# Two-layer modulated transformer with feed-forward blocks and a three-branch gated mixer

A Trainium2 kernel in Tile, and a series of changes to it. Each change is traced through the code, then its result is given.

Each of the two layers runs a feed-forward block, a mixer (pooling, indexed attention and HGRN branches) and a second feed-forward block over 512 tokens of width 1024, with the residual stream resident in the `xt` tiles. Matrix products are written as units: `split` or `split_rows` turns raw weights into high and low float32r parts, and `mm3` accumulates three products per block into a PSUM bank. `Pace` keeps estimated clocks per engine, and `pace.tick` advances generator tasks such as `ada`, `indexer` and `hgrn_head` between the main products. Most working tiles share tag `w` of `wp`, with 75 slots; the weight parts that `split` makes rotate through three `hi` and three `lo` buffers in `hp`. Tile derives all semaphores from the order in which the code writes the accesses, and `keep_in_program_order` pins chosen instructions.

## The inputs

The reference program's inputs, by name, type and shape:

~~~text
x: float32 [1, 512, 1024]
c: float32 [1, 1024]
w_ada: float32 [2, 1024, 9216]
b_ada: float32 [2, 9216]
ln_g: float32 [2, 3, 1024]
ln_b: float32 [2, 3, 1024]
ffn_w_in: float32 [2, 2, 1024, 5632]
ffn_w_out: float32 [2, 2, 2816, 1024]
mix_w_in: float32 [2, 1024, 6728]
pool_w: float32 [2, 4, 64, 64]
pool_scale: float32 [2, 256]
rel_bias: float32 [32, 4]
hgrn_lb: float32 [2, 512]
hgrn_norm_g: float32 [2, 512]
w_branch: float32 [2, 1024, 1024]
w_out: float32 [2, 1024, 1024]
~~~

## The kernel

This version passes the check below. Parts that the changes do not touch are left out, as marked.

~~~python
import math
from contextlib import ExitStack
import numpy as np
import concourse.bass as bass
import concourse.tile as tile
from concourse import mybir
from concourse._compat import with_exitstack
F32 = mybir.dt.float32
F32R = mybir.dt.float32r
U8 = mybir.dt.uint8
AF = mybir.ActivationFunctionType
ALU = mybir.AluOpType
AX = mybir.AxisListType
P = 128
D = 1024
T = 512
DEPTH = 2
DFF = 2816
KT = D // P
NTOK = T // P
NFF = DFF // P
NH = 4
IH = 8
SLOTS = 75
ALPHA = (2 * DEPTH) ** 0.25
LN_EPS = 1e-5
RMS_EPS = 1e-6
KEY_MAX = 1.0 - 1e-6
IDX_SCALE = (64 ** -0.5) * (8 ** -0.5)
TOPK = 128
HALVES = (slice(0, 64), slice(64, 128))
ADA_EVERY = 17000.0
NEG = -1e30
FAR = -3.0e38
MARK = -3.4e38
BW = 640
C_A, C_Q, C_V, C_QI, C_KI, C_HQ, C_HF, C_HI, C_HG, C_G = 0, 256, 768, 1024, 1536, 1608, 2120, 2632, 3144, 3656
K_ID, K_SUM, K_CM, K_RS, K_RC, K_IW, K_OH = 0, 128, 256, 768, 1280, 1312, 1314
K_MK = K_OH + BW
K_END = K_MK + P + 2 * 256
def shape_constants():
    k = np.zeros((P, K_END), np.float32)
    p = np.arange(P)
    k[:, K_ID:K_ID + P] = np.eye(P)
    k[:, K_SUM:K_SUM + P] = p[:, None] % 32 == p[None, :] % 32
    k[:, K_CM + 384:K_CM + 512] = np.where(p[None, :] <= p[:, None], 0.0, FAR)
    k[:, K_RS:K_RS + T] = (np.arange(T) % 8 != 0)[None, :]
    for g, w in enumerate((2, 4, 8, 16)):
        r = slice(64 * (g % 2), 64 * (g % 2) + 64)
        k[r, K_RC + 16 * (g // 2):K_RC + 16 * (g // 2) + 16] = 1.0 / np.minimum(np.arange(1, 17), w)
        k[r, K_IW + g // 2] = 1.0 / w
# ... lines 52 to 59 left out
    for n, w in enumerate((8, 16)):
        right = p[(p // w) % 2 == 1]
        lv = (p[:, None] // (2 * w) == right[None, :] // (2 * w)) & ((p[:, None] // w) % 2 == 0)
        m[:, P + 256 * n:P + 256 * (n + 1)] = np.tile(lv, (1, 4))
    return k
class Task:
    def __init__(self, gen, t):
        self.gen, self.t, self.want, self.done = gen, t, None, False
class Pace:
    SLACK = {"V": 2500.0, "S": 2500.0, "G": 4000.0}
    MARGIN = 700.0
    def __init__(self, tc):
        self.tc = tc
        self.clk = {"PE": 0.0, "V": 0.0, "S": 0.0, "G": 0.0}
        self.tasks, self.cur, self.free, self.ticks = [], None, 4, 0
    def cost(self, e, op, n, f32):
        if e == "PE":
            return 147.0 if op == "transpose" else (4.0 * n if f32 else max(n, 256)) / 2.4
        if e == "V":
            return 65.0 + n / (1.92 if op in ("tensor_scalar", "tensor_copy") else 0.96)
        if e == "S":
            return 190.0 + n / 1.4
        return 90.0 + n * (1.0 if op == "tensor_scalar" else 2.2)
    def op(self, e, name, aps, f32, ins):
        n = max(math.prod(a.shape[1:]) for a in aps)
        t0 = self.cur.t if self.cur else self.clk["PE"]
        end = max(self.clk[e], t0) + self.cost(e, name, n, f32)
        self.clk[e] = end
        if self.cur:
            self.cur.t = end + 100.0
            if e == "PE":
                self.tc.keep_in_program_order(ins)
    def spawn(self, gen, delay=0.0):
        task = Task(gen, self.clk["PE"] + delay)
        self.tasks.append(task)
        return task
    def ready(self, task):
        if task.want == "PE":
            return self.clk["PE"] >= task.t + self.MARGIN
        if task.want == "bank":
            return self.free > 0
        if task.want is None:
            return True
        if task.want == "tick":
            return self.ticks > task.seen
        if callable(task.want):
            return task.want()
        return self.clk[task.want] <= self.clk["PE"] + self.SLACK[task.want]
    def step(self, task):
        self.cur = task
        try:
            task.want, task.seen = next(task.gen), self.ticks
        except StopIteration:
            task.done = True
            self.tasks.remove(task)
        self.cur = None
    def tick(self):
        if self.cur is None:
            self.ticks += 1
            for task in list(self.tasks):
                while not task.done and self.ready(task):
                    self.step(task)
    def join(self, *tasks):
        while not all(t.done for t in tasks):
            self.tick()
            if not all(t.done for t in tasks):
                self.clk["PE"] += 200.0
class Paced:
    def __init__(self, pace, eng, name):
        self.pace, self.eng, self.name = pace, eng, name
    def __getattr__(self, op):
        f = getattr(self.eng, op)
        def call(*a, **k):
            ins = f(*a, **k)
            if op != "dma_start":
                out = [k["out"] if "out" in k else a[0]]
                if self.name != "PE":
                    out += [v for v in (*a, *k.values()) if hasattr(v, "shape")]
                self.pace.op(self.name, op, out, self.name == "PE" and a[1].dtype == F32, ins)
            return ins
        return call
@with_exitstack
def kernel_body(
    ctx: ExitStack,
    tc: tile.TileContext,
    x: bass.AP,
    c: bass.AP,
    w_ada: bass.AP,
# ... lines 148 to 155 left out
    rel_bias: bass.AP,
    hgrn_lb: bass.AP,
    hgrn_norm_g: bass.AP,
    w_branch: bass.AP,
    w_out: bass.AP,
    consts: bass.AP,
    out: bass.AP,
):
    nc = tc.nc
    pace = Pace(tc)
    V, S, G, PE = (Paced(pace, e, n) for e, n in ((nc.vector, "V"), (nc.scalar, "S"), (nc.gpsimd, "G"), (nc.tensor, "PE")))
    cp = ctx.enter_context(tc.tile_pool(name="cp", bufs=1))
    wp = ctx.enter_context(tc.tile_pool(name="wp", bufs=SLOTS))
    rp = ctx.enter_context(tc.tile_pool(name="rp", bufs=2))
    hp = ctx.enter_context(tc.tile_pool(name="hp", bufs=3))
    sp = ctx.enter_context(tc.tile_pool(name="sp", bufs=8))
    mp = ctx.enter_context(tc.tile_pool(name="mp", bufs=2))
    pm = ctx.enter_context(tc.tile_pool(name="pm", bufs=4, space=bass.MemoryType.PSUM))
    pq = ctx.enter_context(tc.tile_pool(name="pq", bufs=4, space=bass.MemoryType.PSUM))
    dp = ctx.enter_context(tc.tile_pool(name="dp", bufs=1, space=bass.MemoryType.DRAM))
    def slot(name, dt=F32):
        return wp.tile([P, T], dt, name=name, tag="w")
    def bank(name):
        return pm.tile([P, 512], F32, name=name, tag="mm")
    def sbank(name):
        return pq.tile([P, 512], F32, name=name, tag="sm")
    def claim(name):
        while pace.free == 0:
            yield "bank"
        pace.free -= 1
        return sbank(name)
    def drop():
        pace.free += 1
    def small(w, name):
        return sp.tile([P, w], F32, name=name, tag="s%d" % w)
    kc = cp.tile([P, K_OH], F32, name="kc")
    nc.sync.dma_start(kc[:, 0:K_CM], consts[:, 0:K_CM])
    ident = kc[:, K_ID:K_ID + P]
    cm = kc[:, K_CM:K_CM + T]
    rs_mask = kc[:, K_RS:K_RS + T]
    mk = cp.tile([P, P + 512], U8, name="mk")
    mhalf = cp.tile([P, 4], F32, name="mhalf")
    V.memset(mhalf, -0.5)
    ones = cp.tile([P, 1], F32, name="ones")
    V.memset(ones, 1.0)
    def load_masks():
        nc.sync.dma_start(kc[:, K_CM:K_OH], consts[:, K_CM:K_OH])
        for o in (0, 320):
            mf = slot("mf")
            nc.sync.dma_start(mf[:, 0:320], consts[:, K_MK + o:K_MK + o + 320])
            G.tensor_copy(mk[:, o:o + 320], mf[:, 0:320])
    def rows_T(srcs, n, dst):
        r = slot("rows")
        o = 0
        for ap, m in srcs:
            nc.sync.dma_start(r[o:o + m, 0:P], ap)
            o += m
        def turn():
            ps = sbank("ps_rows")
            PE.transpose(ps[:, 0:n], r[0:n, 0:P], ident[0:n, 0:n])
            tc.keep_in_program_order(V.tensor_copy(dst, ps[:, 0:n]))
        return turn
    condT = cp.tile([P, 8], F32, name="condT")
    rows_T([(c.rearrange("o (r p) -> (o r) p", p=P), 8)], 8, condT)()
    S.activation(condT, condT, AF.Silu)
    badaT = cp.tile([P, 144], F32, name="badaT")
    parT = cp.tile([P, 20], F32, name="parT")
    psT, ngT, lbT = parT[:, 0:4], parT[:, 4:12], parT[:, 12:20]
    def early_params():
        turns = [rows_T([(b_ada[l:l + 1].rearrange("l (r p) -> (l r) p", p=P), 72)], 72, badaT[:, 72 * l:72 * l + 72])
                 for l in range(DEPTH)]
        turns.append(rows_T([(pool_scale.rearrange("l (r p) -> (l r) p", p=P), 4),
                (hgrn_norm_g.rearrange("l (r p) -> (l r) p", p=P), 8),
                (hgrn_lb.rearrange("l (r p) -> (l r) p", p=P), 8)], 20, parT))
        return turns
    modT = {}
    def load_raw(src, k, w, name):
        r = rp.tile([P, k, w], F32, name=name, tag="raw")
        nc.sync.dma_start(r, src.rearrange("(k p) c -> p k c", p=P))
        return r
    def ada_chunk(l, j, q, red):
        acc = slot("ada_acc")
        c0 = j * 3072 + q * 512
        raw = []
        def load():
            k = len(raw)
            if k < KT:
                raw.append(slot("ada_raw"))
                tc.keep_in_program_order(nc.sync.dma_start(raw[k], w_ada[l, k * P:k * P + P, c0:c0 + 512]))
        for k in range(3):
            load()
        t = pace.clk["PE"] + 3000.0
        yield lambda: pace.clk["PE"] >= t
        for k in range(KT):
            load()
            yield "V"
            if k == 0:
                V.tensor_scalar(acc, raw[k], condT[:, 0:1], None, op0=ALU.mult)
            else:
                V.scalar_tensor_tensor(acc, raw[k], condT[:, k:k + 1], acc, op0=ALU.mult, op1=ALU.add)
        tr = slot("ada_tr")
        V.transpose(tr, acc)
        yield "V"
        V.tensor_reduce(red, tr.rearrange("p (b c) -> p b c", c=32), axis=AX.X, op=ALU.add)
    def ada_sum(l, j, q0, n, red):
        if (l, j) not in modT:
            modT[l, j] = mp.tile([P, 24], F32, name="modT", tag="modT", bufs=4)
        pace.cur.t += 14000.0
        yield "PE"
        ps = yield from claim("ps_ada")
# ... lines 266 to 268 left out
        for g in range(4):
            r = slice(32 * g, 32 * g + 32)
            V.tensor_tensor(modT[l, j][r, q0 * 4:(q0 + n) * 4], sums[r, g], badaT[r, o:o + 4 * n], op=ALU.add)
        drop()
    def gate_bc(l, j):
        g = small(8, "gt")
        V.tensor_scalar(g, modT[l, j][:, 16:24], 0.5, 0.5, op0=ALU.mult, op1=ALU.add)
        yield "PE"
        ps = yield from claim("ps_gt")
        PE.transpose(ps[0:8, 0:P], g, ident)
        row = mp.tile([8, P], F32, name="grow", tag="grow")
        S.activation(row, ps[0:8, 0:P], AF.Copy)
        drop()
        d = dp.tile([1, D], F32, name="gd_%d_%d" % (l, j))
        G.dma_start(d.rearrange("o (r p) -> (o r) p", p=P), row)
        gate_d[l, j] = d
    gate_d, ada_t, ada_at = {}, {}, [0.0]
    def ada(l, j, qs):
        red = mp.tile([P, 64], F32, name="red", tag="red")
        q0 = qs[0]
        for q in qs:
            yield lambda: pace.clk["PE"] >= ada_at[0]
            ada_at[0] = pace.clk["PE"] + ADA_EVERY
            yield from ada_chunk(l, j, q, red[:, (q - q0) * 16:(q - q0) * 16 + 16])
            if q in (3, 5):
                yield from ada_sum(l, j, q0, q + 1 - q0, red)
                q0 = 4
        yield from gate_bc(l, j)
    def bcast(row, name):
        res = []
        for h in range(2):
            b = slot(name)
            nc.sync.dma_start(b, row[:, h * 512:h * 512 + 512].broadcast_to([P, 512]))
            res.append(b)
        return res
    def split(src, shape):
        hi = hp.tile(shape, F32R, name="whi", tag="hi")
        lo = hp.tile(shape, F32R, name="wlo", tag="lo")
        S.activation(hi, src, AF.Copy)
        V.tensor_tensor(lo, src, hi.bitcast(F32), op=ALU.subtract)
        return hi, lo
    def split_slot(src, name):
        hi, lo = slot(name + "h", F32R), slot(name + "l", F32R)
        S.activation(hi, src, AF.Copy)
        V.tensor_tensor(lo, src, hi.bitcast(F32), op=ALU.subtract)
        return hi, lo
    def split_rows(src):
        return tuple(zip(*(split_slot(src[:, i], "wk") for i in range(2))))
    def row(w, i, cs):
        return w[i][:, cs] if isinstance(w, tuple) else w[:, i, cs]
    def mm3(ps, st, mv, first, last):
        (sh, sl), (mh, ml) = st, mv
        PE.matmul(ps, sh, mh, start=first, stop=False)
        PE.matmul(ps, sh, ml, start=False, stop=False)
        PE.matmul(ps, sl, mh, start=False, stop=last)
        pace.tick()
    def proj_T(wt, xs, ps, k0=0, nk=KT, tok=slice(0, T)):
        for k in range(k0, k0 + nk):
            mm3(ps, (wt[0][:, k], wt[1][:, k]), (xs[k][0][:, tok], xs[k][1][:, tok]), k == k0, k == k0 + nk - 1)
    def once(f):
        got = []
        def get():
            if not got:
                got.append(f())
            return got[0]
        return get
    def col_units(Wd, c0, n, fns, w=256, raw=None):
        for o in range(0, n, w):
            r = (lambda: raw) if raw is not None else once(lambda o=o: load_raw(Wd[:, c0 + o:c0 + o + min(w, n - o)], KT, min(w, n - o), "raw"))
            for u in range(0, min(w, n - o), P):
                cw = min(P, n - o - u)
                yield (lambda r=r, u=u, cw=cw: split(r()[:, :, u:u + cw], [P, KT, cw])), fns[(o + u) // P]
    def row_units(pairs, nk, Wd, n, w, consume, tail=4):
        for dh in range(n):
            ps, held = [], []
            for k0 in range(0, nk, 4):
                kn = min(4, nk - k0)
                r = once(lambda k0=k0, kn=kn, dh=dh: load_raw(Wd[k0 * P:(k0 + kn) * P, dh * w:dh * w + w], kn, w, "raw_d"))
                for o in range(0, kn, 2):
                    def mm(wt, kb=k0 + o, dh=dh, ps=ps, held=held):
                        if not ps:
                            ps += [bank("ps_d") for _ in range(NTOK)]
                        held.append((kb, wt))
                        if nk - tail <= kb < nk - 2:
                            return
                        for t in range(NTOK):
                            tt = slice(t * P, t * P + P)
                            for kb_, (hi, lo) in held:
                                for i in range(2):
                                    ah, al = pairs[kb_ + i]
                                    mm3(ps[t][:, 0:w], (ah[:, tt], al[:, tt]), (row(hi, i, slice(0, w)), row(lo, i, slice(0, w))), kb_ + i == 0, kb_ + i == nk - 1)
                            if kb == nk - 2:
                                consume(dh, t, ps[t])
                        held.clear()
                    kept = n > 1 and dh == n - 1 and k0 + o >= nk - tail
                    yield (lambda r=r, o=o, kept=kept: split_rows(r()[:, o:o + 2]) if kept else split(r()[:, o:o + 2], [P, 2, w])), mm
    xt = [[None, None] for _ in range(NTOK)]
    def load_x(q):
        for t in range(NTOK):
            if q % 2 == 0:
                xt[t][q // 2] = slot("x")
            c0 = q % 2 * 256
            tc.keep_in_program_order(nc.sync.dma_start(xt[t][q // 2][:, c0:c0 + 256], x[0, t * P:t * P + P, q * 256:q * 256 + 256]))
    modT[0, 0] = mp.tile([P, 24], F32, name="modT", tag="modT", bufs=4)
    gb0 = cp.tile([P, 8], F32, name="gb0")
    raw0 = {}
    def pairs0(a):
        return a.rearrange("p (n c) -> p n c", n=2)
    def load_first(q):
        for k in range(KT):
            raw0[q, k] = slot("ada0")
            tc.keep_in_program_order(nc.sync.dma_start(pairs0(raw0[q, k]),
                                                       pairs0(w_ada[0, k * P:k * P + P, 0:2 * D])[:, :, 256 * q:256 * q + 256]))
    def ada_first(q):
        pin = tc.keep_in_program_order
        acc = slot("ada_acc")
        def chain():
            for k in range(KT):
                pin(V.tensor_scalar(acc, raw0[q, k], condT[:, k:k + 1], None, op0=ALU.mult) if k == 0 else
                    V.scalar_tensor_tensor(acc, raw0[q, k], condT[:, k:k + 1], acc, op0=ALU.mult, op1=ALU.add))
        def finish():
            ps, mod = sbank("ps_ada"), modT[0, 0]
            for r in range(4):
                pin(PE.matmul(ps[:, r:r + 1], acc[:, r * P:r * P + P], ones, start=True, stop=True))
            pin(V.tensor_tensor(pairs0(mod[:, 0:16])[:, :, 2 * q:2 * q + 2], pairs0(ps[:, 0:4]),
                                pairs0(badaT[:, 0:16])[:, :, 2 * q:2 * q + 2], op=ALU.add))
            pin(V.tensor_scalar(gb0[:, 2 * q:2 * q + 2], mod[:, 8 + 2 * q:10 + 2 * q], 1.0, None, op0=ALU.add))
        return chain, finish
    load_first(0)
    param_turns = early_params()
    lnT = cp.tile([P, 96], F32, name="lnT")
    omlb = cp.tile([P, 8], F32, name="omlb")
    def late_params():
        load_masks()
        rows_T([(ln_g.rearrange("l j (r p) -> (l j r) p", p=P), 48), (ln_b.rearrange("l j (r p) -> (l j r) p", p=P), 48)], 96, lnT)()
        pin = tc.keep_in_program_order
        mx, e, sm = small(4, "lbm"), small(8, "lbe"), small(4, "lbs")
        pin(V.tensor_tensor(mx, lbT[:, 0:4], lbT[:, 4:8], op=ALU.max))
        for l in range(DEPTH):
            pin(V.tensor_tensor(e[:, 4 * l:4 * l + 4], lbT[:, 4 * l:4 * l + 4], mx, op=ALU.subtract))
        pin(S.activation(e, e, AF.Exp))
        pin(V.tensor_tensor(sm, e[:, 0:4], e[:, 4:8], op=ALU.add))
        pin(V.reciprocal(sm, sm))
        for l in range(DEPTH):
            pin(V.tensor_tensor(e[:, 4 * l:4 * l + 4], e[:, 4 * l:4 * l + 4], sm, op=ALU.mult))
        pin(V.tensor_tensor(sm, e[:, 0:4], e[:, 4:8], op=ALU.add))
        pin(V.tensor_tensor(omlb[:, 4:8], sm, e[:, 0:4], op=ALU.subtract))
        pin(V.tensor_tensor(omlb[:, 0:4], e[:, 0:4], e[:, 0:4], op=ALU.subtract))
        pin(V.tensor_scalar(omlb, omlb, -1.0, 1.0, op0=ALU.mult, op1=ALU.add))
    bias_r = dp.tile([NH, BW], F32, name="bias_r")
    bias_d = dp.tile([NH, P * BW], F32, name="bias_d")
    def make_bias():
        oh = [slot("oh"), slot("oh2")]
        nc.sync.dma_start(oh[0][0:32, :], consts[0:32, K_OH:K_OH + 512])
        nc.sync.dma_start(oh[1][0:32, 0:P], consts[0:32, K_OH + 512:K_OH + 640])
        rb = mp.tile([32, NH], F32, name="rb", tag="rb", bufs=1)
        nc.sync.dma_start(rb, rel_bias)
        pace.cur.t += 5000.0
        for n, (o, w) in enumerate(((0, 512), (512, 128))):
            yield "PE"
# ... lines 429 to 432 left out
            drop()
            nc.sync.dma_start(bias_r[:, o:o + w], sb[0:NH, 0:w])
        for h in range(NH):
            nc.sync.dma_start(bias_d[h].rearrange("(p f) -> p f", f=BW), bias_r[h:h + 1, :].broadcast_to([P, BW]))
    def prep_scales(l, j):
        gb = small(16, "gb")
        mod = modT[l, j]
        o = (l * 3 + j - 1) * 8
        V.scalar_tensor_tensor(gb[:, 0:8], mod[:, 8:16], 1.0, lnT[:, o:o + 8], op0=ALU.add, op1=ALU.mult)
        V.scalar_tensor_tensor(gb[:, 8:16], mod[:, 8:16], 1.0, lnT[:, 48 + o:56 + o], op0=ALU.add, op1=ALU.mult)
        V.tensor_tensor(gb[:, 8:16], gb[:, 8:16], mod[:, 0:8], op=ALU.add)
        return gb
    def prep_half(gb, xs, half, ks=range(KT)):
        for k2 in ks[::2]:
# ... lines 447 to 453 left out
            for k in (k2, k2 + 1):
                hm = mp.tile([P, 256], F32, name="hm", tag="hm", bufs=4)
# ... lines 456 to 466 left out
    def begin_next(l, j, half):
        l, j = (l, j + 1) if j < 2 else (l + 1, 0)
        if l == DEPTH:
            return
        if half == 0:
            if (l, j) in ada_t:
                pace.join(ada_t[l, j])
            xs = [(slot("xh", F32R), slot("xl", F32R)) for _ in range(KT)]
            nxt[l, j] = [xs, prep_scales(l, j)]
        xs, gb = nxt[l, j][0:2]
        nxt[l, j].append(pace.spawn(prep_half(gb, xs, half), max(0.0, max(pace.clk["V"], pace.clk["G"]) - pace.clk["PE"])))
    def entry(l, j, xs, units, evict):
        ws, pss = [], []
        def first(wt, i):
            if i == 0:
                xs.extend(nxt[l, j][0])
# ... lines 483 to 495 left out
    def entry0(xs, Wd, raws, evict):
        pin = tc.keep_in_program_order
        rawx = [[slot("rawx").rearrange("p (k c) -> p k c", k=4) for _ in range(2)] for _ in range(2)]
        def load_w(q):
            rows = slice(256 * q, 256 * q + 256)
            for o, r in zip((0, DFF), raws):
                pin(nc.sync.dma_start(r[:, 2 * q:2 * q + 2], Wd[rows, o:o + 256].rearrange("(k p) c -> p k c", p=P)))
            for o, r in zip((256, DFF + 256), rawx):
                pin(nc.sync.dma_start(r[q // 2][:, q % 2 * 2:q % 2 * 2 + 2], Wd[rows, o:o + P].rearrange("(k p) c -> p k c", p=P)))
# ... lines 505 to 513 left out
        for n in range(3):
            ws.append([(a[:, 0:4], a[:, 4:8]) for a in (hp.tile([P, KT, P], F32R, name="w" + t, tag=t) for t in ("hi", "lo"))])
# ... lines 516 to 519 left out
        def transposed(k):
            pxs[k] = sbank("ps_x")
            for t in range(NTOK):
                pin(PE.transpose(pxs[k][:, t * P:t * P + P], xt[t][k // 4][:, (k % 4) * P:(k % 4) * P + P], ident))
        def modulated(q):
            for k in (2 * q, 2 * q + 1):
                a = slot("hm")
                pin(S.activation(a, pxs[k], AF.Identity, scale=gb0[:, k:k + 1], bias=modT[0, 0][:, k:k + 1]))
                pin(S.activation(xs[k][0], a, AF.Copy))
                pin(V.tensor_tensor(xs[k][1], a, xs[k][0].bitcast(F32), op=ALU.subtract))
        def weights(q):
            kr = slice(q % 2 * 2, q % 2 * 2 + 2)
            for n, (hi, lo) in enumerate(ws):
                src = raws[n % 2][:, 2 * q:2 * q + 2, n // 2 * P:n // 2 * P + P] if n < 4 else rawx[n % 2][q // 2][:, kr]
                pin(S.activation(hi[q // 2][:, kr], src, AF.Copy))
                pin(V.tensor_tensor(lo[q // 2][:, kr], src, hi[q // 2][:, kr].bitcast(F32), op=ALU.subtract))
        def products(k, ns):
            for n in ns:
                hi, lo = (a[k // 4][:, k % 4] for a in ws[n])
                for i, (a, b) in enumerate(((hi, xs[k][0]), (lo, xs[k][0]), (hi, xs[k][1]))):
                    pin(PE.matmul(pss[n], a, b, start=k == 0 and i == 0, stop=k == KT - 1 and i == 2))
        steps[0][0]()
        for turn in param_turns:
            turn()
        steps[0][1]()
# ... lines 545 to 560 left out
        late_params()
    def affine(l, j):
        l, j = (l, j - 1) if j else (l - 1, 2)
        if l < 0:
            return
        gr = bcast(ln_g[l, j:j + 1], "lng")
        br = bcast(ln_b[l, j:j + 1], "lnb")
        yield
        for h in range(2):
            for t in range(NTOK):
                for r, op in ((gr, ALU.mult), (br, ALU.add)):
                    tc.keep_in_program_order(V.tensor_tensor(xt[t][h], xt[t][h], r[h], op=op))
                yield
    def beside(units, gen):
        def go(mm):
            def f(wt):
                mm(wt)
                next(gen, None)
            return f
        for sp_, mm in units:
            yield sp_, go(mm)
    def finish(t, mv, rstd, gr, br):
        nb = small(1, "nb")
        V.scalar_tensor_tensor(nb, mv[:, 0:1], -1.0, rstd, op0=ALU.mult, op1=ALU.mult)
        a, b = xt[t]
        S.activation(b, b, AF.Identity, scale=rstd, bias=nb)
        e = V if t == NTOK - 1 else G
        e.tensor_tensor(b, b, gr[1], op=ALU.mult)
        V.scalar_tensor_tensor(a, a, mv[:, 0:1], gr[0], op0=ALU.subtract, op1=ALU.mult)
        V.scalar_tensor_tensor(a, a, rstd, br[0], op0=ALU.mult, op1=ALU.add)
        e.tensor_tensor(b, b, br[1], op=ALU.add)
        for h in range(2):
            nc.sync.dma_start(out[0, t * P:t * P + P, h * 512:h * 512 + 512], xt[t][h])
    def residual_norm(l, j):
        stats, gate, fin = {}, [], []
        final = l == DEPTH - 1 and j == 2
        def consume(dh, t, ps):
            if not gate:
                gate.extend(bcast(gate_d.pop((l, j)), "gate"))
            if t not in stats:
                stats[t] = mp.tile([P, 2, 6], F32, name="stats", tag="stats", bufs=4)
                if final and not fin:
                    fin.extend((bcast(ln_g[l, j:j + 1], "lng"), bcast(ln_b[l, j:j + 1], "lnb")))
            tmp = slot("tmp")
            V.tensor_tensor(tmp, ps, gate[dh], op=ALU.mult)
            V.scalar_tensor_tensor(xt[t][dh], xt[t][dh], ALPHA, tmp, op0=ALU.mult, op1=ALU.add)
            V.bn_stats(out=stats[t][:, dh, :], in_=xt[t][dh])
            if dh == 1:
                mv = small(2, "mv")
                V.bn_aggr(out=mv, in_=stats[t])
                rstd = small(1, "rstd")
                G.tensor_scalar(rstd, mv[:, 1:2], LN_EPS, None, op0=ALU.add)
                G.tensor_tensor(rstd, rstd, mhalf[:, 0:1], op=ALU.pow)
                if final:
                    finish(t, mv, rstd, *fin)
                    return
                for h in range(2):
                    V.tensor_scalar(xt[t][h], xt[t][h], mv[:, 0:1], rstd, op0=ALU.subtract, op1=ALU.mult)
                if t % 2:
                    begin_next(l, j, t // 2)
        return consume
    def ffn(l, f, background):
        j = 2 * f
        xs, hT, gate_ps = [], [], {}
        W1, W2 = ffn_w_in[l, f], ffn_w_out[l, f]
        def evict(n, ps):
            if n == 0:
                background()
            if n % 2 == 0:
                gate_ps[n // 2] = ps
                return
            s = slot("s")
            S.activation(s, gate_ps.pop(n // 2), AF.Silu)
            V.tensor_tensor(s, s, ps, op=ALU.mult)
            hT.append(split_slot(s, "h"))
        def run(n):
            def mm(wt):
                ps = bank("ps_f")
                proj_T(wt, xs, ps)
                evict(n, ps)
            return mm
        units = []
        raws = (None, None) if l + j else [rp.tile([P, KT, 256], F32, name="raw", tag="raw") for _ in range(2)]
        for i in (range(0, NFF, 2) if l + j else range(3, NFF, 2)):
            m = min(2, NFF - i)
            g, u = (list(col_units(W1, o + i * P, m * P, [run(2 * (i + a) + b) for a in range(m)])) for b, o in enumerate((0, DFF)))
            units += [v for pair in zip(g, u) for v in pair]
        if l + j:
            yield from entry(l, j, xs, units[0:3], evict)
        else:
            entry0(xs, W1, raws, evict)
        yield from units[3 if l + j else 0:]
        yield from beside(row_units(hT, NFF, W2, 2, 512, residual_norm(l, j), 6), affine(l, j))
    def mixer(l):
        xs = []
        W = mix_w_in[l]
        st = {}
        kiT, qiT, qT, kT, iv, hq, ya, yb, yc = [], [], [], [], [], {}, [], [], []
        tasks = {}
        def run(fn):
            def mm(wt):
                ps = bank("ps_m")
                m = wt[0].shape[2]
                proj_T(wt, xs, ps[0:m])
                fn(ps)
            return mm
        def take_ki(ps):
            wi, kh, kl = slot("wi"), slot("kih", F32R), slot("kil", F32R)
            S.activation(wi[64:72], ps[64:72], AF.Copy)
            for r in HALVES:
                S.activation(kh[r], ps[0:64], AF.Copy)
            for r in HALVES:
                V.tensor_tensor(kl[r], ps[0:64], kh[0:64].bitcast(F32), op=ALU.subtract)
            kiT.extend((wi, kh, kl))
            st["wiN"] = mp.tile([P, NTOK, IH], F32, name="wiN", tag="wiN")
        def take_qi(ps):
            for o, r in enumerate(HALVES):
                q = slot("qiT", F32R)
                S.activation(q[r], ps[r], AF.Copy)
                V.tensor_tensor(q[HALVES[1 - o]], ps[r], q[r].bitcast(F32), op=ALU.subtract)
                qiT.append(q)
            if len(qiT) == IH:
                tasks["idx"] = pace.spawn(indexer(st, *kiT, qiT), 600.0)
        def take_qk(n, ps):
            if n < 2:
                for o, r in enumerate(HALVES):
                    q = slot("qT", F32R)
                    S.activation(q[r], ps[r], AF.Copy, scale=0.125)
                    V.scalar_tensor_tensor(q[HALVES[1 - o]], ps[r], 0.125, q[r].bitcast(F32), op0=ALU.mult, op1=ALU.subtract)
                    qT.append(q)
                return
# ... lines 692 to 698 left out
            if n == 3:
                tasks["att"] = pace.spawn(attention(l, qT, kT, st, tasks["idx"], yb))
        def take_v(dh, t, ps):
            if t == 0:
                st["v"] = [slot("vN"), slot("vN2")]
            S.activation(st["v"][t // 2][:, (t % 2) * 256:(t % 2) * 256 + 256], ps[:, 0:256], AF.Copy)
        def take_i(dh, t, ps):
            v = slot("iv")
            S.activation(v, ps, AF.Copy)
            iv.append(v)
        def take_h(kind, h, ps):
            o = slot("hproj")
            S.activation(o, ps, AF.Sigmoid if kind == "f" else AF.Silu, scale=-1.0 if kind == "f" else 1.0)
            hq[kind, h] = o
            if kind == "f":
                tasks[h] = pace.spawn(hgrn_head(l, h, hq["q", h], o, hq["g", h], iv, yc), 600.0)
        def take_a(g2, ps):
            a = slot("a")
            S.activation(a, ps, AF.Copy)
            tasks["a", g2] = pace.spawn(pool_branch(l, g2, a, ya), 600.0)
        gates = {}
        def take_g(d, b, ps):
            g = slot("gate")
            S.activation(g, ps, AF.Tanh, scale=0.5)
            gates[d, b] = g
        merged, ys, aff = [], [], affine(l, 1)
        def branch(d):
            def mm(wt):
                if not ys:
                    pace.join(*tasks.values())
                    ys.extend(ya + yb + [y for _, y in sorted(yc, key=lambda y: y[0])])
                m = None
                for b, (k0, nk) in enumerate(((0, 2), (2, 2), (4, 4))):
                    ps = bank("ps_br")
                    proj_T(wt, ys, ps, k0=k0, nk=nk)
                    g = gates.pop((d, b))
                    V.scalar_tensor_tensor(g, g, 1.0, ps, op0=ALU.add, op1=ALU.mult)
                    if m is not None:
                        G.tensor_tensor(g, g, m, op=ALU.add)
                    m = g
                merged.append(split_slot(m, "mg"))
                next(aff)
            return mm
        def gate_units(i):
            for b in range(3):
                yield from col_units(W, C_G + b * D + i * 256, 256,
                                     [run(lambda ps, d=2 * i + o, b=b: take_g(d, b, ps)) for o in range(2)])
        first = list(col_units(W, C_KI, 72, [None])) + list(col_units(W, C_QI, 512, [run(take_qi)] * 4))
        yield from entry(l, 1, xs, first[0:3], lambda n, ps: take_ki(ps) if n == 0 else take_qi(ps))
        yield from first[3:]
        yield from row_units(xs, KT, W[:, C_HI:C_HI + 512], 1, 512, take_i)
        for h2 in range(2):
            for kind, base in (("q", C_HQ), ("g", C_HG), ("f", C_HF)):
                yield from col_units(W, base + h2 * 256, 256,
                                     [run(lambda ps, kind=kind, h=2 * h2 + o: take_h(kind, h, ps)) for o in range(2)])
        yield from col_units(W, C_A, 256, [run(lambda ps, g2=g2: take_a(g2, ps)) for g2 in range(2)])
        yield from row_units(xs, KT, W[:, C_V:C_V + 256], 1, 256, take_v)
        yield from col_units(W, C_Q, 512, [run(lambda ps, n=n: take_qk(n, ps)) for n in range(4)])
        yield from gate_units(0)
        yield from gate_units(1)
        for i in range(4):
            yield from col_units(w_branch[l], i * 256, 256, [branch(2 * i), branch(2 * i + 1)])
            if i + 2 < 4:
                yield from gate_units(i + 2)
        yield from beside(row_units(merged, KT, w_out[l], 2, 512, residual_norm(l, 1), 6), aff)
    def indexer(st, wi, kh, kl, qiT):
        t0 = pace.cur.t
        yield "PE"
        ps = yield from claim("ps_wi")
        for t in range(NTOK):
            PE.transpose(ps[:, t * IH:t * IH + IH], wi[64:72, t * P:t * P + P], ident[64:72, 64:72])
        V.tensor_scalar(st["wiN"].rearrange("p t h -> p (t h)"), ps[:, 0:NTOK * IH], IDX_SCALE, None, op0=ALU.mult)
        drop()
        sel = st["sel"] = [slot("sel") for _ in range(NTOK)]
        V.tensor_scalar(sel[0][:, 0:P], cm[:, T - P:T], 0.0, NEG, op0=ALU.is_lt, op1=ALU.mult)
        for b in range(1, NTOK):
            w = (b + 1) * P
            sc = sel[b]
            for h in range(IH):
                pace.cur.t = t0
                yield "V"
                yield "PE"
                ps = yield from claim("ps_sc")
                for i, kk in enumerate((kh, kl)):
                    PE.matmul(ps[:, 0:w], qiT[h][:, b * P:b * P + P], kk[:, 0:w], start=i == 0, stop=i == 1)
                r = slot("relu")
                S.activation(r[:, 0:w], ps[:, 0:w], AF.Relu)
                drop()
                V.scalar_tensor_tensor(sc[:, 0:w], r[:, 0:w], st["wiN"][:, b, h:h + 1], cm[:, T - w:T] if h == 0 else sc[:, 0:w],
                                       op0=ALU.mult, op1=ALU.add)
        for r in range(TOPK // 8):
            for b in range(1, NTOK):
                w = (b + 1) * P
                yield "V"
                m8 = small(8, "m8")
                V.max(out=m8, in_=sel[b][:, 0:w])
                V.match_replace(out=sel[b][:, 0:w], in_to_replace=m8, in_values=sel[b][:, 0:w], imm_value=MARK)
        for b in range(1, NTOK):
            w = (b + 1) * P
            V.tensor_scalar(sel[b][:, 0:w], sel[b][:, 0:w], MARK, NEG, op0=ALU.is_gt, op1=ALU.mult)
    def hgrn_head(l, h, qf, sg, sgate, iv, yc):
        om = omlb[:, 4 * l + h:4 * l + h + 1]
        A = slot("lf")
# ... lines 802 to 830 left out
        def halves(a, m):
            return a.rearrange("p (b two m) -> p b two m", two=2, m=m)
# ... lines 833 to 910 left out
    def pool_branch(l, g2, a, ya):
# ... lines 912 to 927 left out
        pw = mp.tile([P, P], F32, name="pw", tag="pw")
# ... lines 929 to 998 left out
        def go():
            if f == 0:
                def chain():
                    if l == 0:
                        yield from ada(0, 0, (4, 5))
                        yield from make_bias()
                    yield from ada(l, 1, range(6))
                ada_t[l, 1] = pace.spawn(chain())
                def after():
                    yield lambda: ada_t[l, 1].done
                    yield from ada(l, 2, range(6))
                ada_t[l, 2] = pace.spawn(after())
            elif l + 1 < DEPTH:
                ada_t[l + 1, 0] = pace.spawn(ada(l + 1, 0, range(6)))
        return go
    def trunk():
        for l in range(DEPTH):
            yield from ffn(l, 0, background(l, 0))
            yield from mixer(l)
            yield from ffn(l, 1, background(l, 1))
# ... lines 1019 to 1025 left out
_INS = ['x', 'c', 'w_ada', 'b_ada', 'ln_g', 'ln_b', 'ffn_w_in', 'ffn_w_out', 'mix_w_in', 'pool_w', 'pool_scale',
        'rel_bias', 'hgrn_lb', 'hgrn_norm_g', 'w_branch', 'w_out']
_OUTS = [((1, 512, 1024), 'float32')]
def kernel(**inputs):
# ... lines 1030 to 1036 left out
    for name, a in arrays.items():
        args.append(nc.dram_tensor(name, a.shape, mybir.dt.from_np(a.dtype), kind="ExternalInput").ap())
    for i, (shape, dtype) in enumerate(_OUTS):
        dt = mybir.dt.from_np(np.dtype(dtype))
        args.append(nc.dram_tensor(f"out_{i}_dram", shape, dt, kind="ExternalOutput").ap())
# ... lines 1042 to 1047 left out
~~~

## The check

Each version is built for the chip and then run in the instruction-level simulator with its race detector on. The run must end, and the outputs must be finite and agree with the reference within bounds. A version can fail by a data race (a PSUM bank conflict among them), a semaphore race, a deadlock, NaN or inf, wrong values, a read of memory that it has not written, or a refusal by the build. The simulator fills memory that was never written with NaN and refuses most reads of bytes that still belong to an earlier tile. Tile gives a tile its slot at its first write; tiles of one tag take their slots in the order in which the code first writes them, while other ready work may be reordered; a deadlock over slots is found when the kernel is built.

## Change 1, to the kernel above

This one passes the check and is taken as given; a later change starts from it.

~~~diff
--- before.py
+++ after.py
@@ -204,11 +204,11 @@
             mf = slot("mf")
             nc.sync.dma_start(mf[:, 0:320], consts[:, K_MK + o:K_MK + o + 320])
             G.tensor_copy(mk[:, o:o + 320], mf[:, 0:320])
-    def rows_T(srcs, n, dst):
+    def rows_T(srcs, n, dst, queue=nc.sync):
         r = slot("rows")
         o = 0
         for ap, m in srcs:
-            nc.sync.dma_start(r[o:o + m, 0:P], ap)
+            queue.dma_start(r[o:o + m, 0:P], ap)
             o += m
         def turn():
             ps = sbank("ps_rows")
~~~

## Change 2, to the kernel above

~~~diff
--- before.py
+++ after.py
@@ -580,17 +580,32 @@
         for sp_, mm in units:
             yield sp_, go(mm)
     def finish(t, mv, rstd, gr, br):
+        last = t == NTOK - 1
+        a, b = xt[t]
         nb = small(1, "nb")
-        V.scalar_tensor_tensor(nb, mv[:, 0:1], -1.0, rstd, op0=ALU.mult, op1=ALU.mult)
-        a, b = xt[t]
-        S.activation(b, b, AF.Identity, scale=rstd, bias=nb)
-        e = V if t == NTOK - 1 else G
-        e.tensor_tensor(b, b, gr[1], op=ALU.mult)
-        V.scalar_tensor_tensor(a, a, mv[:, 0:1], gr[0], op0=ALU.subtract, op1=ALU.mult)
-        V.scalar_tensor_tensor(a, a, rstd, br[0], op0=ALU.mult, op1=ALU.add)
-        e.tensor_tensor(b, b, br[1], op=ALU.add)
-        for h in range(2):
-            nc.sync.dma_start(out[0, t * P:t * P + P, h * 512:h * 512 + 512], xt[t][h])
+        def own(x, h, cs):
+            pin(V.scalar_tensor_tensor(x[:, cs], x[:, cs], mv[:, 0:1], gr[h][:, cs], op0=ALU.subtract, op1=ALU.mult))
+            yield
+            pin(V.scalar_tensor_tensor(x[:, cs], x[:, cs], rstd, br[h][:, cs], op0=ALU.mult, op1=ALU.add))
+            yield
+        pin = tc.keep_in_program_order
+        lo, hi = slice(0, 256), slice(256, 512)
+        rest = hi if last else slice(0, 512)
+        first = own(a, 0, slice(0, 512))
+        next(first)
+        pin(V.scalar_tensor_tensor(nb, mv[:, 0:1], -1.0, rstd, op0=ALU.mult, op1=ALU.mult))
+        S.activation(b[:, rest], b[:, rest], AF.Identity, scale=rstd, bias=nb)
+        G.tensor_tensor(b[:, rest], b[:, rest], gr[1][:, rest], op=ALU.mult)
+        next(first)
+        G.tensor_tensor(b[:, rest], b[:, rest], br[1][:, rest], op=ALU.add)
+        nc.sync.dma_start(out[0, t * P:t * P + P, 0:512], a)
+        if last:
+            for _ in own(b, 1, lo):
+                pass
+            nc.sync.dma_start(out[0, t * P:t * P + P, 512:768], b[:, lo])
+            nc.sync.dma_start(out[0, t * P:t * P + P, 768:D], b[:, hi])
+        else:
+            nc.sync.dma_start(out[0, t * P:t * P + P, 512:D], b)
     def residual_norm(l, j):
         stats, gate, fin = {}, [], []
         final = l == DEPTH - 1 and j == 2
@@ -650,7 +665,7 @@
         else:
             entry0(xs, W1, raws, evict)
         yield from units[3 if l + j else 0:]
-        yield from beside(row_units(hT, NFF, W2, 2, 512, residual_norm(l, j), 6), affine(l, j))
+        yield from beside(row_units(hT, NFF, W2, 2, 512, residual_norm(l, j), 6 if l + f < DEPTH else 8), affine(l, j))
     def mixer(l):
         xs = []
         W = mix_w_in[l]
@@ -737,7 +752,6 @@
                         G.tensor_tensor(g, g, m, op=ALU.add)
                     m = g
                 merged.append(split_slot(m, "mg"))
-                next(aff)
             return mm
         def gate_units(i):
             for b in range(3):
~~~

This change rewrites `finish` in column pieces, raises the last `ffn`'s `row_units` tail to 8, and removes `next(aff)` from `branch`. Two things are to be checked: whether `affine(l, 1)` takes every step on `xt` before `residual_norm(l, 1)` reads the tile concerned, and whether the three buffers each of `hi` and `lo` in `hp` can serve the units that `held` keeps at `dh == 0`.

`affine(l, 1)` stops at a bare `yield` after its `bcast` calls and then after each of eight steps, `xt[0][0]` to `xt[3][0]` and `xt[0][1]` to `xt[3][1]`, so it needs nine `next` calls. With `next(aff)` gone from `branch`, only `beside` over `row_units(merged, KT, ...)` advances it. `nk` is 8, so each `dh` has units `kb` 0, 2, 4 and 6, and `go` runs `mm(wt)` before `next(gen, None)`.

At `dh == 0` three calls fetch the rows and finish `xt[0][0]` and `xt[1][0]`. Unit 6 then runs `consume(0, t)` for all four `t`, so `xt[2][0]` and `xt[3][0]` enter the residual and `bn_stats` without gain and bias; their steps follow on the summed tiles. At `dh == 1`, `xt[2][1]` is stepped after normalisation and `xt[3][1]` never: eight calls give seven steps.

The fourth held `hi` takes unit 14's buffer once that unit's products in all four banks are done. Token rows 256 to 511 leave the mixer with wrong values.

Verdict: it gives wrong values.

Result: the version gave wrong values.

~~~text
output 0 (1, 512, 1024): relative error 2.516e-02 (under 2e-2 is asked for); farthest at (0, 311, 159): -1.919108510017395 for -2.2031373977661133
~~~

## Change 3, to the kernel above

This one passes the check and is taken as given; a later change starts from it.

~~~diff
--- before.py
+++ after.py
@@ -609,7 +609,7 @@
                 mv = small(2, "mv")
                 V.bn_aggr(out=mv, in_=stats[t])
                 rstd = small(1, "rstd")
-                G.tensor_scalar(rstd, mv[:, 1:2], LN_EPS, None, op0=ALU.add)
+                V.tensor_scalar(rstd, mv[:, 1:2], LN_EPS, None, op0=ALU.add)
                 G.tensor_tensor(rstd, rstd, mhalf[:, 0:1], op=ALU.pow)
                 if final:
                     finish(t, mv, rstd, *fin)
~~~

## Change 4, on top of change 1

~~~diff
--- before.py
+++ after.py
@@ -226,7 +226,7 @@
                  for l in range(DEPTH)]
         turns.append(rows_T([(pool_scale.rearrange("l (r p) -> (l r) p", p=P), 4),
                 (hgrn_norm_g.rearrange("l (r p) -> (l r) p", p=P), 8),
-                (hgrn_lb.rearrange("l (r p) -> (l r) p", p=P), 8)], 20, parT))
+                (hgrn_lb.rearrange("l (r p) -> (l r) p", p=P), 8)], 20, parT, nc.gpsimd))
         return turns
     modT = {}
     def load_raw(src, k, w, name):
@@ -363,12 +363,12 @@
                     kept = n > 1 and dh == n - 1 and k0 + o >= nk - tail
                     yield (lambda r=r, o=o, kept=kept: split_rows(r()[:, o:o + 2]) if kept else split(r()[:, o:o + 2], [P, 2, w])), mm
     xt = [[None, None] for _ in range(NTOK)]
-    def load_x(q):
+    def load_x(q, queue=nc.sync):
         for t in range(NTOK):
             if q % 2 == 0:
                 xt[t][q // 2] = slot("x")
             c0 = q % 2 * 256
-            tc.keep_in_program_order(nc.sync.dma_start(xt[t][q // 2][:, c0:c0 + 256], x[0, t * P:t * P + P, q * 256:q * 256 + 256]))
+            tc.keep_in_program_order(queue.dma_start(xt[t][q // 2][:, c0:c0 + 256], x[0, t * P:t * P + P, q * 256:q * 256 + 256]))
     modT[0, 0] = mp.tile([P, 24], F32, name="modT", tag="modT", bufs=4)
     gb0 = cp.tile([P, 8], F32, name="gb0")
     raw0 = {}
@@ -394,8 +394,8 @@
                                 pairs0(badaT[:, 0:16])[:, :, 2 * q:2 * q + 2], op=ALU.add))
             pin(V.tensor_scalar(gb0[:, 2 * q:2 * q + 2], mod[:, 8 + 2 * q:10 + 2 * q], 1.0, None, op0=ALU.add))
         return chain, finish
+    param_turns = early_params()
     load_first(0)
-    param_turns = early_params()
     lnT = cp.tile([P, 96], F32, name="lnT")
     omlb = cp.tile([P, 8], F32, name="omlb")
     def late_params():
~~~

This change loads the rows for `parT` through `nc.gpsimd`, gives `load_x` a `queue` parameter, and calls `early_params` before `load_first(0)`. Two things are to be checked: whether all twenty rows of the `parT` staging tile `r` have landed before its `PE.transpose` reads them, and whether the `rows` and `ada0` tiles, first written in the new order, can all obtain slots of tag `w`.

The `parT` staging tile is filled by three DMAs, to partitions 0:4, 4:12 and 12:20 in columns `0:P`, since `o` advances by 4, 8 and 8. `PE.transpose(ps[:, 0:n], r[0:n, 0:P], ident[0:n, 0:n])` with `n` 20 reads exactly that region. The DMA page of the Trainium skill says that issue order does not order landing and that only a semaphore's full 16 means the data is there. Tile records each DMA as a writer of `r`, so the transpose waits for all three, whichever queue issues them.

`early_params` first writes three `rows` tiles and `load_first(0)` eight `ada0` tiles. The only earlier tile of tag `w` is the `rows` tile for `condT`. Twelve tiles meet 75 slots, so each gets one without any release. Each `turn` needs its own `r`, `ident` and a bank of tag `sm`, so no `rows` tile waits for a later slot to be read and freed. `load_x` without a queue argument still issues on `nc.sync`.

Verdict: it passes the check.

Result: the version passed the check.

## Change 5, on top of change 3

~~~diff
--- before.py
+++ after.py
@@ -580,17 +580,32 @@
         for sp_, mm in units:
             yield sp_, go(mm)
     def finish(t, mv, rstd, gr, br):
+        last = t == NTOK - 1
+        a, b = xt[t]
         nb = small(1, "nb")
-        V.scalar_tensor_tensor(nb, mv[:, 0:1], -1.0, rstd, op0=ALU.mult, op1=ALU.mult)
-        a, b = xt[t]
-        S.activation(b, b, AF.Identity, scale=rstd, bias=nb)
-        e = V if t == NTOK - 1 else G
-        e.tensor_tensor(b, b, gr[1], op=ALU.mult)
-        V.scalar_tensor_tensor(a, a, mv[:, 0:1], gr[0], op0=ALU.subtract, op1=ALU.mult)
-        V.scalar_tensor_tensor(a, a, rstd, br[0], op0=ALU.mult, op1=ALU.add)
-        e.tensor_tensor(b, b, br[1], op=ALU.add)
-        for h in range(2):
-            nc.sync.dma_start(out[0, t * P:t * P + P, h * 512:h * 512 + 512], xt[t][h])
+        def own(x, h, cs):
+            pin(V.scalar_tensor_tensor(x[:, cs], x[:, cs], mv[:, 0:1], gr[h][:, cs], op0=ALU.subtract, op1=ALU.mult))
+            yield
+            pin(V.scalar_tensor_tensor(x[:, cs], x[:, cs], rstd, br[h][:, cs], op0=ALU.mult, op1=ALU.add))
+            yield
+        pin = tc.keep_in_program_order
+        lo, hi = slice(0, 256), slice(256, 512)
+        rest = hi if last else slice(0, 512)
+        first = own(a, 0, slice(0, 512))
+        next(first)
+        pin(V.scalar_tensor_tensor(nb, mv[:, 0:1], -1.0, rstd, op0=ALU.mult, op1=ALU.mult))
+        S.activation(b[:, rest], b[:, rest], AF.Identity, scale=rstd, bias=nb)
+        G.tensor_tensor(b[:, rest], b[:, rest], gr[1][:, rest], op=ALU.mult)
+        next(first)
+        G.tensor_tensor(b[:, rest], b[:, rest], br[1][:, rest], op=ALU.add)
+        nc.sync.dma_start(out[0, t * P:t * P + P, 0:512], a)
+        if last:
+            for _ in own(b, 1, lo):
+                pass
+            nc.sync.dma_start(out[0, t * P:t * P + P, 512:768], b[:, lo])
+            nc.sync.dma_start(out[0, t * P:t * P + P, 768:D], b[:, hi])
+        else:
+            nc.sync.dma_start(out[0, t * P:t * P + P, 512:D], b)
     def residual_norm(l, j):
         stats, gate, fin = {}, [], []
         final = l == DEPTH - 1 and j == 2
@@ -650,7 +665,7 @@
         else:
             entry0(xs, W1, raws, evict)
         yield from units[3 if l + j else 0:]
-        yield from beside(row_units(hT, NFF, W2, 2, 512, residual_norm(l, j), 6), affine(l, j))
+        yield from beside(row_units(hT, NFF, W2, 2, 512, residual_norm(l, j), 6 if l + f < DEPTH else 8), affine(l, j))
     def mixer(l):
         xs = []
         W = mix_w_in[l]
@@ -737,7 +752,6 @@
                         G.tensor_tensor(g, g, m, op=ALU.add)
                     m = g
                 merged.append(split_slot(m, "mg"))
-                next(aff)
             return mm
         def gate_units(i):
             for b in range(3):
@@ -759,8 +773,8 @@
         for i in range(4):
             yield from col_units(w_branch[l], i * 256, 256, [branch(2 * i), branch(2 * i + 1)])
             if i + 2 < 4:
-                yield from gate_units(i + 2)
-        yield from beside(row_units(merged, KT, w_out[l], 2, 512, residual_norm(l, 1), 6), aff)
+                yield from beside(gate_units(i + 2), aff)
+        yield from row_units(merged, KT, w_out[l], 2, 512, residual_norm(l, 1), 6)
     def indexer(st, wi, kh, kl, qiT):
         t0 = pace.cur.t
         yield "PE"
~~~

This change rewrites `finish` in column pieces, raises the last `ffn`'s `row_units` tail to 8, and advances `aff` beside `gate_units(i + 2)`. Two things are to be checked: whether the `hi`/`lo` buffers and `wp` slots suffice for the units that `held` keeps with the longer tail, and whether those gate units take every step of `affine(l, 1)` before `residual_norm(l, 1)` reads `xt`.

In the last `ffn`, `l + f` is 2, so the tail is 8 of 22 and `held` gathers units 14, 16, 18 and 20. At `dh == 0` the first three fill the `hi` and `lo` buffers. These matmuls are written with `pace.cur` None, so they are not pinned; only products in one bank follow each other. Unit 14's products for all four `t` therefore run without unit 20 and free its buffers. At `dh == 1` the kept units take 16 `wk` slots; with `hT` 44, `xt` 8, gate rows 2, `lng` and `lnb` 4 this is 74 of 75, and `tmp` rotates in the last.

`affine(l, 1)` needs nine `next` calls. `gate_units` yields three times two units and runs beside `aff` for `i` 0 and 1: twelve calls, all written before the `w_out` units whose `consume` reads `xt`.

In `finish`, the last `b` is cut at column 256: `own` covers `lo`, the activation and GpSimd cover `hi`, and each applies mean, `rstd`, gain and bias once before its DMA.

Verdict: it passes the check.

Result: the version passed the check.

## Change 6, on top of change 5

~~~diff
--- before.py
+++ after.py
@@ -752,6 +752,7 @@
                         G.tensor_tensor(g, g, m, op=ALU.add)
                     m = g
                 merged.append(split_slot(m, "mg"))
+                next(aff)
             return mm
         def gate_units(i):
             for b in range(3):
@@ -773,8 +774,8 @@
         for i in range(4):
             yield from col_units(w_branch[l], i * 256, 256, [branch(2 * i), branch(2 * i + 1)])
             if i + 2 < 4:
-                yield from beside(gate_units(i + 2), aff)
-        yield from row_units(merged, KT, w_out[l], 2, 512, residual_norm(l, 1), 6)
+                yield from gate_units(i + 2)
+        yield from beside(row_units(merged, KT, w_out[l], 2, 512, residual_norm(l, 1), 6), aff)
     def indexer(st, wi, kh, kl, qiT):
         t0 = pace.cur.t
         yield "PE"
~~~

This change restores `next(aff)` in `branch` and puts `aff` beside the `w_out` row units instead of the later gate units. Two things are to be checked: whether every step of `affine(l, 1)` on a tile of `xt` precedes the read of that tile in `residual_norm(l, 1)`, and whether the `lng` and `lnb` tiles fit the 75 `wp` slots over their new lifetime.

`affine(l, 1)` needs nine `next` calls: one for the `lng` and `lnb` rows, then `xt[0][0]` to `xt[3][0]` and `xt[0][1]` to `xt[3][1]`. `branch` serves `d` 0 to 7, so `next(aff)` runs eight times, below the nine yields, and leaves only `xt[3][1]`. `beside` makes the ninth call after the first `w_out` unit. There `nk` is 8 and the tail 6: unit 0 only multiplies, units 2 and 4 are held, and `consume` first runs at `kb == 6`. Every step is thus written before any read of `xt` by `consume`, and Tile keeps that order for each tile.

The rows hold at most four slots from the first `branch` to that unit. After `gate_units(3)` there are `xs` 16, `ys` 16, `xt` 8, `gates` 12, `merged` 8 and the rows 4, which is 64; `split_slot` in `branch` adds 2. `pace.join(*tasks.values())` has already ended the mixer's tasks. An `ada_chunk` alongside adds `acc` and up to four unread `ada_raw` tiles, making 71 of 75.

Verdict: it passes the check.

Result: the version passed the check.

## Change 7, to the kernel above

~~~diff
--- before.py
+++ after.py
@@ -650,7 +650,7 @@
         else:
             entry0(xs, W1, raws, evict)
         yield from units[3 if l + j else 0:]
-        yield from beside(row_units(hT, NFF, W2, 2, 512, residual_norm(l, j), 6), affine(l, j))
+        yield from beside(row_units(hT, NFF, W2, 2, 512, residual_norm(l, j), 6 if l + f < DEPTH else 8), affine(l, j))
     def mixer(l):
         xs = []
         W = mix_w_in[l]
~~~

This change raises the `row_units` tail from 6 to 8 for the last `ffn` only. Two things are to be checked: whether the three buffers each of `hi` and `lo` in `hp` can serve the four units gathered in `held` at `dh == 0`, and whether the 75 `wp` slots hold the four kept `wk` units at `dh == 1` beside `hT`, `xt` and the broadcast rows.

`l + f < DEPTH` is false only for `l` 1, `f` 1. With `nk` 22 and tail 8, units 14, 16 and 18 return early from `mm`, and unit 20 multiplies all four. At `dh == 0` the first three fill the three `hi` and three `lo` buffers, and unit 20 needs a fourth pair. The loop writes bank `t` 0 first, but these matmuls run with `pace.cur` None and are not pinned. Unit 14's products for `t` 1 to 3 wait for no product outside their own banks, so they go ahead of unit 20 and free unit 14's pair. By the Trainium skill's PSUM page, a starting matmul clears bits only in its own bank, so the four sums stay apart.

At `dh == 1` each kept unit takes four `wk` slots through `split_rows`, 16 for units 14 to 20. `hT` has 22 pairs, 44 slots; `xt` 8, gate rows 2, `lng` and `lnb` 4. That is 74, and each `tmp` is freed after its add into `xt`, so one slot suffices for it.

Verdict: it passes the check.

Result: the version passed the check.
